# A change to a kernel

A Trainium2 kernel in raw Bass. Each change is traced through the code before it is run; then its result is given, and at the end why.

## The inputs

From the reference program:

~~~python
D_MODEL = 1024
BATCH = 1
SEQ = 256
DEPTH = 1
EPS = 1e-5
ROPE_THETA = 10000.0
GLA_HEADS = 4
GLA_DK = 64
GLA_DV = 128
GLA_GATE_RANK = 16
GLA_GATE_TEMP = 16.0
GLA_CHUNK = 64
GLA_QK = GLA_HEADS * GLA_DK
GLA_V = GLA_HEADS * GLA_DV
DIL_PAIRS = ((128, 1), (512, 4), (2048, 16))
DIL_GROUPS = 3
DIL_HEADS = 4
DIL_HEAD_DIM = 128
DIL_BLOCK = 128
DIL_W = DIL_GROUPS * DIL_HEADS * DIL_HEAD_DIM
DIL_OUT = DIL_HEADS * DIL_HEAD_DIM
N_BRANCHES = 2
MEM_LEN = 256
XATTN_HEADS = 4
XATTN_HEAD_DIM = 128
N_EXPERTS = 32
TOP_K = 4
D_FF = D_MODEL
SWIGLU_ALPHA = 1.702
SWIGLU_LIMIT = 7.0
MOE_BLOCK = 256
IN_SIZES = (GLA_QK, GLA_QK, GLA_V, GLA_V, GLA_GATE_RANK, DIL_W, DIL_W, DIL_W)
D_IN = 2 * GLA_QK + 2 * GLA_V + GLA_GATE_RANK + 3 * DIL_W
kernel_name = "hybrid_gla_dilated_moe_block"
~~~

The reference program's inputs, by name, type and shape:

~~~text
x: float32 [1, 256, 1024]
mem: float32 [1, 256, 1024]
positions: int32 [1, 256]
norm1_g: float32 [1, 1024]
w_in: float32 [1, 1024, 6160]
w_gla_a2: float32 [1, 16, 256]
b_gla_a2: float32 [1, 256]
gla_norm_g: float32 [1, 512]
w_branch_gla: float32 [1, 512, 1024]
w_branch_dil: float32 [1, 512, 1024]
w_branch_gate: float32 [1, 1024, 2048]
b_branch_gate: float32 [1, 2048]
w_mix_out: float32 [1, 1024, 1024]
norm2_g: float32 [1, 1024]
mem_norm_g: float32 [1, 1024]
w_xq: float32 [1, 1024, 512]
w_xkv: float32 [1, 1024, 1024]
w_xo: float32 [1, 512, 1024]
norm3_g: float32 [1, 1024]
w_router: float32 [1, 1024, 32]
b_router: float32 [1, 32]
w_gate: float32 [1, 32, 1024, 1024]
b_gate: float32 [1, 32, 1024]
w_up: float32 [1, 32, 1024, 1024]
b_up: float32 [1, 32, 1024]
w_down: float32 [1, 32, 1024, 1024]
b_down: float32 [1, 32, 1024]
final_norm_g: float32 [1024]
~~~

## The kernel

This version passes the check below. Parts that the changes do not touch are left out, as marked.

~~~python
from contextlib import ExitStack
import numpy as np
import concourse.bass as bass
from concourse import mybir
F32 = mybir.dt.float32
F16 = mybir.dt.float16
I32 = mybir.dt.int32
U32 = mybir.dt.uint32
ALU = mybir.AluOpType
ACT = mybir.ActivationFunctionType
AX = mybir.AxisListType.X
P = 128
T = 256
TT = T // P
D = 1024
C = D // P
M = 256
EPS = 1e-5
DK = 64
GH = 4
DH = 128
NG = 3
NH = 4
SUB = 32
NSUB = P // SUB
E = 32
TOPK = 4
SLOTS = 64
EG = 4
GROUPS = E // EG
ROUNDS = T // SLOTS
LIMIT = 7.0
ALPHA = 1.702
NEG = -1.0e30
GLA_SCALE = DK ** -0.5
ATT_SCALE = DH ** -0.5
TWO_PI_HI = 6.28125
TWO_PI_LO = 2 * np.pi - TWO_PI_HI
MAGIC = 12582912.0
UNIT = 4096
NSLOT = 8
EARLY = 3
BANKS = 8
HALVES = ["q_g", "k_g", "v_g0", "v_g1", "r_g0", "r_g1"]
# ... lines 45 to 47 left out
HALF = 2048
WS = 64.0
FILLS = ["vec"] + [f"x_T{i}" for i in range(4)] + ["q_g", "k_g", "alr", "v_g0", "v_g1", "r_g0", "r_g1", "lg"]
# ... lines 51 to 71 left out
LAST_FILL = {k: k for k in HALVES if k in FILLS}
LAST_FILL.update({"gla0": "bg1", "dil0": "bd1", "gla1": "bg3", "dil1": "bd3", "xv1": "xv11", "xo0": "xo01", "xo1": "xo11"})
_N = FILLS.index("f_T0")
BANK = {f: i % BANKS if i < _N else (i - _N) % 4 for i, f in enumerate(FILLS)}
TURN = {f: sum(BANK[e] == BANK[f] for e in FILLS[:i]) for i, f in enumerate(FILLS)}
USES = [sum(BANK[f] == b for f in FILLS) for b in range(BANKS)]
def _program(nc, A, out):
    ctx = ExitStack()
    with ctx:
        def sb(name, shape, dt=F32):
            return ctx.enter_context(nc.sbuf_tensor(name, shape, dt))
        def sem(name):
            return ctx.enter_context(nc.semaphore(name))
# ... lines 85 to 110 left out
        def region(r, at, *shape):
            n = int(np.prod(shape))
            v = r[:, at:at + n]
            if len(shape) == 1:
                return v
            names = "abcdef"[:len(shape)]
            return v.rearrange(f"p ({' '.join(names)}) -> p {' '.join(names)}",
                               **{k: s for k, s in zip(names[1:], shape[1:])})
# ... lines 119 to 121 left out
        kr = region(ring, at + 3072, NG * 2, 2, T)
        vd = region(ring, at + 6144, TT, NG * NH * DH)
        brows = region(ring, at + 6144, 2, D)
        kS = region(ring, at + 9216, 2, TT, NSUB, P)
        S = region(ring, at + 11264, 2, 9 * P)
        rot = region(ring, at + 11264, 2, 2, T)
        PT = region(ring, at + 13568, 2, NG, 3 * P)
        B = region(ring, at + 13568, 2, T)
# ... lines 130 to 137 left out
        def parts(r, at, chunks):
            return r[:, at:at + chunks * T].bitcast(F16).rearrange("p (k c t) -> p k c t", k=2, c=chunks)
        def paired(u):
            return cut[u % EARLY].rearrange("p k (i c n) -> p k i c n", i=2, c=C)
        def rotary_cut(u, part, i):
            src = raw[u % EARLY].rearrange("p (c i n) -> p c i n", c=2 * C, i=2)
            dst = cut[u % EARLY].rearrange("p k (i c n) -> p k i c n", i=2, c=2 * C)
            return dst[:, part, i], src[:, :, i]
# ... lines 146 to 148 left out
        memx = region(reg_m, 0, TT, D)
# ... lines 150 to 158 left out
        w2 = region(reg_g, 2304, T)
        w_alr = region(reg_g, 2560, C, 16)
# ... lines 161 to 183 left out
        xq = region(reg_l, 0, NH, T)
# ... lines 185 to 189 left out
        pos_i = region(reg_l, 512, T).bitcast(I32)
        invf = region(reg_l, 768, 1)
# ... lines 192 to 195 left out
        idx_f = region(reg_l, 2064, TT, TOPK)
        top = region(reg_l, 2080, TT, 8)
        g4 = region(reg_l, 2096, TT, TOPK)
        logit = region(reg_l, 2112, TT, E)
        pt = [ctx.enter_context(nc.psum_tensor(f"bank{b}", [P, 512], F32)) for b in range(BANKS)]
        ld_x = [sem(f"ld_x{t}") for t in range(TT)]
        ld_mem, ld_small, ld_alr, ld_route, ld_late, ld_brows, consts = (sem(n) for n in
            ("ld_mem", "ld_small", "ld_alr", "ld_route", "ld_late", "ld_brows", "consts"))
        half_ld = [sem(f"half_ld{s}") for s in range(EARLY)]
        w_high, w_low = sem("w_high"), sem("w_low")
        x_high = sem("x_high")
        alr_cut = sem("alr_cut")
        late_ld = [sem(f"late_ld{s}") for s in range(NSLOT)]
        gu_half, dn_half = sem("gu_half"), sem("dn_half")
        full = [sem(f"full{b}") for b in range(BANKS)]
        free = [sem(f"free{b}") for b in range(BANKS)]
        dve_chain, act_chain, pool_chain = sem("dve_chain"), sem("act_chain"), sem("pool_chain")
        norm_ss, norm_xn = sem("norm_ss"), sem("norm_xn")
# ... lines 214 to 230 left out
        def take(eng, name):
            eng.wait_ge(full[BANK[name]], TURN[name] + 1)
            return pt[BANK[name]]
        def emptied(eng, name):
            eng.wait_ge(free[BANK[name]], TURN[name] + 1)
        def chain(eng, s):
            count = [0]
            def link(ins):
                count[0] += 1
                ins.then_inc(s, 1)
                eng.wait_ge(s, count[0])
            return link
        def bc(ap, n):
            return ap.unsqueeze(2).to_broadcast([ap.shape[0], ap.shape[1], n])
        def mid(ap, n):
            return ap.unsqueeze(1).to_broadcast([ap.shape[0], n, ap.shape[1]])
        OFF_QG, OFF_VG, OFF_RG, OFF_AL, OFF_QD = 0, 512, 1024, 1536, 1552
        w_in = A["w_in"][0].rearrange("(c p) n -> p c n", p=P)
# ... lines 249 to 253 left out
        SRC = {"q_g": w_in[:, :, OFF_QG:OFF_QG + 256], "k_g": w_in[:, :, OFF_QG + 256:OFF_VG]}
# ... lines 255 to 270 left out
        def expert_groups(eng, body):
            with eng.Fori(0, GROUPS) as n:
                body(n, n)
            eng.wait_ge(over_ready, 1)
            more = eng.value_load(over[0:1, 0:1], min_val=0, max_val=1)
            with eng.If(more > 0):
                with eng.Fori(1, ROUNDS) as r:
                    if eng.engine == nc.vector.engine:
                        next_round(eng, r)
                    with eng.Fori(0, GROUPS) as n:
                        body(n, r * GROUPS + n)
                eng.nop()
        @block.sync
        def _(sp):
            xt_src = A["x"][0].rearrange("(t p) d -> p t d", p=P)
            for t in range(TT):
                sp.dma_start(h[:, t, :], xt_src[:, t, :]).then_inc(ld_x[t], 16)
            for u, name in enumerate(HALVES):
                if u >= EARLY:
                    sp.wait_ge(w_low, u - EARLY + 1)
                sp.dma_start(raw[u % EARLY].rearrange("p (c n) -> p c n", n=SRC[name].shape[2]), SRC[name])\
                    .then_inc(half_ld[u % EARLY], 16)
            mats = [A[k][0].rearrange("e (p c) n -> e p (c n)", c=C) for k in ("w_gate", "w_up", "w_down")]
            ORDER = ((0, 0), (1, 0), (0, 1), (1, 1), (2, 0), (2, 1))
            def load(v, e, m, half):
                s = v % NSLOT
                src = mats[m][bass.ds(e, 1), :, half * UNIT:(half + 1) * UNIT]
                sp.dma_start(slot[s], src.rearrange("e p n -> p (e n)")).then_inc(late_ld[s], 16)
            per = 6 * EG
            LEFT = (gu_half, gu_half, h_full, h_full, dn_half, y_full)
            def slot_left(v, e0):
                sp.wait_ge(LEFT[(v - NSLOT) % 6], e0 + ((v - NSLOT) // 6 + 1))
            for v in range(per):
                if v == 0:
                    sp.wait_ge(w_low, len(HALVES))
                elif v == 1:
                    take(sp, "xo11")
                elif v == EARLY:
                    take(sp, "pv1")
                elif v >= NSLOT:
                    slot_left(v, 0)
                load(v, v // 6, *ORDER[v % 6])
            def body(n, k):
                for v in range(per):
                    slot_left(v, k * EG)
                    load(v, n * EG + v // 6, *ORDER[v % 6])
            with sp.Fori(1, GROUPS) as n:
                body(n, n)
            sp.wait_ge(over_ready, 1)
            more = sp.value_load(over[0:1, 0:1], min_val=0, max_val=1)
            with sp.If(more > 0):
                with sp.Fori(1, ROUNDS) as r:
                    with sp.Fori(0, GROUPS) as n:
                        body(n, r * GROUPS + n)
                sp.nop()
            for t in range(TT):
                sp.wait_ge(fin_ready, t + 1)
                sp.dma_start(out[0, t * P:(t + 1) * P, :], out_sb[:, t, :]).then_inc(stored, 16)
            sp.wait_ge(stored, 16 * TT)
        SMALL = 16 * 9
        @block.gpsimd
        def _(pool):
            link = chain(pool, pool_chain)
            roots = [0]
            def root(a, b):
                roots[0] += 1
                pool.wait_ge(root_asked, roots[0])
                pool.tensor_tensor(st[:, a:b], st[:, a:b], neg_half[:, 0:b - a], ALU.pow).then_inc(root_done, 1)
            link(pool.memset(ident[:], 0.0))
            pool.affine_select(out=ident[:], in_=ident[:], compare_op=ALU.not_equal, fill=1.0, base=0,
                               pattern=[[-1, P]], channel_multiplier=1).then_inc(consts, 1)
            link(pool.memset(neg_half[:], -0.5))
            root(0, 2)
            link(pool.memset(tri16[:], 1.0 / 16))
            pool.affine_select(out=tri16[:], in_=tri16[:], compare_op=ALU.is_ge, fill=0.0, base=0,
                               pattern=[[1, P]], channel_multiplier=-1).then_inc(consts, 1)
            link(pool.memset(tri_s[:], 1.0))
            pool.affine_select(out=tri_s[:], in_=tri_s[:], compare_op=ALU.is_gt, fill=0.0, base=0,
                               pattern=[[1, P]], channel_multiplier=-1).then_inc(consts, 1)
            pool.memset(ones[:], 1.0).then_inc(consts, 1)
            pool.memset(alr[0:32, :], 1.0).then_inc(consts, 1)
            pool.memset(kS, 0.0).then_inc(consts, 1)
            pool.iota(iota_s[:], pattern=[[1, SLOTS]], base=0, channel_multiplier=0,
                      allow_small_or_imprecise_dtypes=True).then_inc(consts, 1)
            pool.iota(iota_e[:], pattern=[[1, E]], base=0, channel_multiplier=0,
                      allow_small_or_imprecise_dtypes=True).then_inc(consts, 1)
            pool.iota(diff_i, pattern=[[1, P]], base=T, channel_multiplier=-1).then_inc(consts, 1)
            pool.dma_start(w_rt[:], A["w_router"][0].rearrange("(p c) e -> p c e", c=C)).then_inc(ld_route, 16)
            pool.dma_start(b_rt[:], A["b_router"]).then_inc(ld_route, 16)
            pool.dma_start(g3[:], A["norm3_g"][0].rearrange("(p c) -> p c", c=C)).then_inc(ld_route, 16)
            link(pool.memset(masks[:, 0:2, :], 0.0))
            pool.affine_select(out=masks[:, 0, :], in_=masks[:, 0, :], compare_op=ALU.is_ge, fill=NEG, base=0,
                               pattern=[[1, P]], channel_multiplier=-1).then_inc(masks_ready, 1)
            pool.wait_ge(mod_ready, 1)
            for m in (1, 3, 5):
                pool.affine_select(out=masks[:, m, :], in_=masks[:, m, :], compare_op=ALU.is_ge, fill=NEG,
                                   base=0, pattern=[[-1, P]], channel_multiplier=1).then_inc(masks_ready, 1)
            root(2, 4)
            root(8, 12)
            root(12, 16)
            root(4, 6)
            take(pool, "xo11")
            pool.dma_start(b_dn[0:E, :], A["b_down"][0]).then_inc(ld_late, 16)
            pool.dma_start(gfin, A["final_norm_g"].rearrange("(a n) -> a n", a=1).to_broadcast([P, D]))\
                .then_inc(ld_late, 16)
            root(6, 8)
            pool.wait_ge(ld_late, 16 * 2)
            root(56, 57)
            root(58, 59)
        @block.scalar
        def _(act):
            link = chain(act, act_chain)
            for name, at_row, n in (("norm1_g", 0, 8), ("mem_norm_g", 8, 8), ("norm2_g", 16, 8),
                                    ("gla_norm_g", 24, 4), ("b_branch_gate", 28, 16)):
                act.dma_start(rows[at_row:at_row + n, :],
                              A[name][0].rearrange("(c p) -> c p", p=P)).then_inc(ld_small, 16)
            act.dma_start(w2[0:16, :], A["w_gla_a2"][0]).then_inc(ld_small, 16)
            act.dma_start(w2[16:17, :], A["b_gla_a2"]).then_inc(ld_small, 16)
            act.dma_start(invf, A["inv_freq"]).then_inc(ld_small, 16)
            act.dma_start(pos_i, A["positions"].to_broadcast([P, T])).then_inc(ld_small, 16)
            act.dma_start(w_alr, w_in[:, :, OFF_AL:OFF_AL + 16]).then_inc(ld_alr, 16)
            for i, k in enumerate(("b_gate", "b_up")):
                act.dma_start(brows[0:E, i, :], A[k][0]).then_inc(ld_brows, 16)
            act.dma_start(memx, A["mem"][0].rearrange("(t p) d -> p t d", p=P)).then_inc(ld_mem, 16)
            def copy(dst, src):
                return act.activation(dst, src, ACT.Copy)
            def unscaled(dst, src):
                return act.activation(dst, src, ACT.Copy, scale=1 / WS)
            def free_bank(name):
                return free[BANK[name]]
            halves = [0]
            def cut_ahead(name):
                while halves[0] < min(HALVES.index(name) + 3, len(HALVES)):
                    u = halves[0]
                    halves[0] += 1
                    act.wait_ge(half_ld[u % EARLY], 16 * (u // EARLY + 1))
                    if u >= EARLY:
                        take(act, LAST_FILL[HALVES[u - EARLY]])
                    if HALVES[u][:3] in ("q_d", "k_d"):
                        for i in range(2):
                            dst, src = rotary_cut(u, 0, i)
                            ins = act.activation(dst, src, ACT.Copy, scale=WS)
                    else:
                        ins = act.activation(cut[u % EARLY][:, 0, :], raw[u % EARLY], ACT.Copy, scale=WS)
                    ins.then_inc(w_high, 1)
            def high(dst, src, scale):
                act.activation(dst, src, ACT.Copy, scale=scale).then_inc(x_high, 1)
            def high_T(prefix, q, dst, gain):
                b = take(act, f"{prefix}{q}")
                for i in range(2):
                    high(dst[:, 0, 2 * q + i, :], b[:, i * T:(i + 1) * T], gain[:, 2 * q + i:2 * q + i + 1])
            def squares(norm, src, junk, t, part, n):
                act.activation(junk[:, t, part * n:(part + 1) * n], src[:, t, part * n:(part + 1) * n], ACT.Square,
                               accum_out=ssq[:, norm, t, part:part + 1]).then_inc(norm_ss, 1)
            for t in range(TT):
                act.wait_ge(ld_x[t], 16)
                squares(0, h, xn, t, 0, D)
            cut_ahead("q_g")
            emptied(act, "vec")
            for q in range(4):
                high_T("x_T", q, aT, vT[:, 0:8])
            for i in range(2):
                act.wait_ge(trig_in, i + 1)
                act.activation(cs[:, i, :], trig[:, 2, :], ACT.Sin).then_inc(trig_out, 1)
            for name, dst in (("q_g", qg), ("k_g", kg)):
                cut_ahead(name)
                b = take(act, name)
                if name == "q_g":
                    act.wait_ge(trig_in, 2)
                unscaled(dst.rearrange("p a b -> p (a b)"), b[:]).then_inc(free_bank(name), 1)
            act.wait_ge(ld_alr, 16)
            act.activation(w_alr16[:, 0], w_alr, ACT.Copy, scale=WS).then_inc(alr_cut, 1)
            b = take(act, "alr")
            act.wait_ge(consts, 9)
            act.activation(alr[0:16, :], b[0:16, 0:T], ACT.Copy, scale=1 / WS).then_inc(free_bank("alr"), 1)
            act.wait_ge(masks_ready, 1)
            act.wait_ge(mod_ready, 1)
            def two_tiles(b):
                return b[:].rearrange("p (t n) -> p t n", t=TT)
# ... lines 450 to 461 left out
            act.activation(lnz, lnz, ACT.Ln, bias=1.0).then_inc(ln_ready, 1)
            for g in range(NG):
                for a in range(2):
                    cut_ahead(f"q_d{g}{a}")
            b = take(act, "cum")
            copy(B.rearrange("p a b -> p (a b)"), b[:]).then_inc(free_bank("cum"), 1)
            act.wait_ge(anchors, 1)
            for fc in range(2):
                for t in range(TT):
                    cut_ahead(f"k_d{fc}{t}")
                    for i in range(NSUB):
                        a0 = t * P + i * SUB
                        act.activation(qS[:, fc, a0:a0 + SUB], B[:, fc, a0:a0 + SUB], ACT.Exp,
                                       bias=st[:, 16 + fc * 8 + t * 4 + i:17 + fc * 8 + t * 4 + i])
                        act.activation(kS[:, fc, t, i, 0:(i + 1) * SUB], B[:, fc, t * P:t * P + (i + 1) * SUB],
                                       ACT.Exp, scale=-1.0, bias=B[:, fc, a0 + SUB // 2:a0 + SUB // 2 + 1])
                act.activation(kX[:, fc, :], B[:, fc, 0:P], ACT.Exp, scale=-1.0, bias=B[:, fc, P - 1:P])
            act.activation(qX, B[:, :, P:T], ACT.Exp).then_inc(gla_exp, 1)
            act.wait_ge(ld_mem, 16)
            for t in range(TT):
                squares(1, memx, xn, t, 0, D)
            for a in range(2):
                cut_ahead(f"k_d2{a}")
            for g in range(NG):
                for a in range(2):
                    cut_ahead(f"v_d{g}{a}")
                    b = take(act, f"v_d{g}{a}")
                    o = g * 512 + a * 256
                    unscaled(vd[:, :, o:o + 256], two_tiles(b)).then_inc(free_bank(f"v_d{g}{a}"), 1)
# ... lines 491 to 498 left out
            def softmax_exp(hd):
                act.wait_ge(s_ready, hd + 1)
                for t, (c0, c1) in enumerate(((0, 3 * P), (3 * P, 9 * P))):
                    act.activation(S[:, hd % 2, c0:c1], S[:, hd % 2, c0:c1], ACT.Exp, scale=ATT_SCALE,
                                   bias=st[:, 36 + 2 * (hd % 2) + t:37 + 2 * (hd % 2) + t],
                                   accum_out=st[:, 40 + 2 * (hd % 2) + t:41 + 2 * (hd % 2) + t]).then_inc(s_exp, 1)
            def probs_T(hd):
                for g in range(2):
                    b = take(act, f"pt{hd}{g}")
                    copy(PT[:, hd % 2, g, :], b[:, 0:3 * P]).then_inc(free_bank(f"pt{hd}{g}"), 1)
            def branch_gates(q):
                cut_ahead(f"eg{q}")
                b = take(act, f"eg{q}")
                for i in range(2):
                    c = 2 * q + i
                    ins = act.activation(gates[:, c, :], b[:, i * T:(i + 1) * T], ACT.Tanh, scale=0.5 / WS,
                                         bias=vT[:, 28 + c:29 + c])
                ins.then_inc(free_bank(f"eg{q}"), 1)
            def out_T(a):
                b = take(act, f"pv{a}")
                high(odT[:, 0, 2 * a:2 * a + 2, :].rearrange("p a b -> p (a b)"), b[:], 1.0)
# ... lines 520 to 530 left out
            def x_keys(a):
                cut_ahead(f"xk{a}")
                b = take(act, f"xk{a}")
                unscaled(xk[:, 2 * a:2 * a + 2, :].rearrange("p a b -> p (a b)"), b[:])\
                    .then_inc(free_bank(f"xk{a}"), 1)
# ... lines 536 to 553 left out
            for q in range(4):
                high_T("c_T", q, aT, vT[:, 16:24])
            cut_ahead("xv1")
            def x_values(t):
                b = take(act, f"xv1{t}")
                unscaled(xv[:, t, 256:512], b[:, 0:256]).then_inc(free_bank(f"xv1{t}"), 1)
            def x_queries(a):
                cut_ahead(f"xq{a}")
                b = take(act, f"xq{a}")
                unscaled(xq[:, 2 * a:2 * a + 2, :].rearrange("p a b -> p (a b)"), b[:])\
                    .then_inc(free_bank(f"xq{a}"), 1)
            x_values(0)
            x_queries(0)
            x_values(1)
            def x_exp(hd):
                act.wait_ge(xs_max, hd + 1)
                b = pt[BANK[f"xs{hd}"]]
                for t in range(TT):
                    act.activation(xP[:, hd % 2, t, :], b[:, t * M:(t + 1) * M], ACT.Exp, scale=ATT_SCALE,
                                   bias=st[:, 44 + 2 * (hd % 2) + t:45 + 2 * (hd % 2) + t],
                                   accum_out=st[:, 48 + 2 * (hd % 2) + t:49 + 2 * (hd % 2) + t])\
                        .then_inc(xs_exp if t == 0 else free_bank(f"xs{hd}"), 1)
            def x_probs_T(hd):
                b = take(act, f"xt{hd}")
                copy(xPT[:, hd % 2].rearrange("p a b -> p (a b)"), b[:]).then_inc(free_bank(f"xt{hd}"), 1)
            def x_out_T(a):
                b = take(act, f"xpv{a}")
                high(oxT[:, 0, 2 * a:2 * a + 2, :].rearrange("p a b -> p (a b)"), b[:], 1.0)
# ... lines 582 to 592 left out
            for n in range(2):
                for t in range(TT):
                    emptied(act, f"xo{n}{t}")
                    squares(3, h, xn, t, n, 512)
            act.wait_ge(ld_route, 48)
            act.wait_ge(top_ready, 1)
            for t in range(TT):
# ... lines 600 to 626 left out
        LINKS = 2 + 3 * 2 * EG
        def next_round(dve, r):
            dve.wait_ge(round_chain, r)
            dve.tensor_scalar(place, place, -float(SLOTS), None, ALU.add).then_inc(round_chain, 1)
            dve.wait_ge(round_chain, r + 1)
            dve.memset(st[:, 62:63], 0.0)
        @block.vector
        def _(dve):
            link = chain(dve, dve_chain)
            roots = [0]
            def rsqrt_mean(dst, src, n):
                dve.tensor_scalar(dst, src, 1.0 / n, EPS, ALU.mult, ALU.add).then_inc(root_asked, 1)
                roots[0] += 1
                dve.wait_ge(root_done, roots[0])
            def free_bank(name):
                return free[BANK[name]]
            squared, halves, highs = [0], [0], [0]
            def cut_ahead(name):
                while halves[0] < min(HALVES.index(name) + 3, len(HALVES)):
                    u = halves[0]
                    halves[0] += 1
                    dve.wait_ge(w_high, u + 1)
                    if HALVES[u][:3] in ("q_d", "k_d"):
                        for i in range(2):
                            dst, src = rotary_cut(u, 1, i)
                            ins = dve.scalar_tensor_tensor(dst, src, WS, rotary_cut(u, 0, i)[0],
                                                           ALU.mult, ALU.subtract)
                    else:
                        ins = dve.scalar_tensor_tensor(cut[u % EARLY][:, 1, :], raw[u % EARLY], WS,
                                                       cut[u % EARLY][:, 0, :], ALU.mult, ALU.subtract)
                    ins.then_inc(w_low, 1)
            def low(dst, src, scale, hi):
                highs[0] += 1
                dve.wait_ge(x_high, highs[0])
                return dve.scalar_tensor_tensor(dst, src, scale, hi, ALU.mult, ALU.subtract)
            def low_T(prefix, q, dst, gain):
                b = take(dve, f"{prefix}{q}")
                highs[0] += 1
                for i in range(2):
                    c = 2 * q + i
                    highs[0] -= i
                    ins = low(dst[:, 1, c, :], b[:, i * T:(i + 1) * T], gain[:, c:c + 1], dst[:, 0, c, :])
                ins.then_inc(free_bank(f"{prefix}{q}"), 1)
            def normed(norm, nparts, src, dst, at):
                squared[0] += TT * nparts
                dve.wait_ge(norm_ss, squared[0])
                if nparts == 1:
                    rsqrt_mean(st[:, at:at + 2], ssq[:, norm, :, 0], D)
                else:
                    link(dve.reduce_sum(st[:, at:at + 2], ssq[:, norm, :, 0:nparts], AX))
                    rsqrt_mean(st[:, at:at + 2], st[:, at:at + 2], D)
                for t in range(TT):
                    dve.tensor_scalar(dst(t), src(t), st[:, at + t:at + t + 1], None, ALU.mult)\
                        .then_inc(norm_xn, 1)
            normed(0, 1, lambda t: h[:, t, :], lambda t: xn[:, t, :], 0)
            b = take(dve, "vec")
            dve.tensor_copy(vT[:, 0:24], b[:, 0:24])
            dve.tensor_scalar(vT[:, 24:28], b[:, 24:28], 0.5 / WS, None, ALU.mult)
            dve.tensor_scalar(vT[:, 28:44], b[:, 28:44], 0.5, None, ALU.mult).then_inc(free_bank("vec"), 1)
            emptied(dve, "vec")
            cut_ahead("q_g")
            for q in range(4):
                low_T("x_T", q, aT, vT[:, 0:8])
            dve.wait_ge(ld_small, SMALL)
            link(dve.tensor_copy(trig[:, 1, :], pos_i))
            link(dve.tensor_scalar(trig[:, 0, :], trig[:, 1, :], invf, None, ALU.mult))
            for i, phase in enumerate((np.pi / 2, 0.0)):
                link(dve.tensor_scalar(trig[:, 1, :], trig[:, 0, :], float(0.5 / np.pi), float(phase * 0.5 / np.pi),
                                       ALU.mult, ALU.add))
                link(dve.tensor_scalar(trig[:, 1, :], trig[:, 1, :], MAGIC, None, ALU.add))
# ... lines 697 to 707 left out
            dve.scalar_tensor_tensor(w_alr16[:, 1], w_alr, WS, w_alr16[:, 0], ALU.mult, ALU.subtract)\
                .then_inc(alr_cut, 1)
            dve.wait_ge(consts, 9)
            dve.wait_ge(masks_ready, 1)
            for m, d in ((2, 4), (4, 16)):
# ... lines 713 to 729 left out
            dve.scalar_tensor_tensor(la.rearrange("p a b -> p (a b)"), b[:], 0.0,
                                     lnz.rearrange("p a b -> p (a b)"), ALU.min, ALU.subtract)\
                .then_inc(free_bank("lg"), 1)
            def rotary(name, dst, before):
                if before:
                    emptied(dve, before)
                cut_ahead(name)
                b = take(dve, name)
                ps = b[:].rearrange("p (a b) -> p a b", a=2)
                dve.tensor_tensor(rot[:, 0], ps, mid(cs[:, 0, :], 2), ALU.mult)
                link(dve.tensor_tensor(rot[:, 1], ps, mid(cs[:, 1, :], 2), ALU.mult))
                dve.tensor_tensor(dst[:, 0, :], rot[:, 0, 0, :], rot[:, 1, 1, :], ALU.subtract)
                dve.tensor_tensor(dst[:, 1, :], rot[:, 0, 1, :], rot[:, 1, 0, :], ALU.add)\
                    .then_inc(free_bank(name), 1)
# ... lines 744 to 746 left out
            for g in range(NG):
                for a in range(2):
                    rotary(f"q_d{g}{a}", qr[:, 2 * g + a], before)
                    before = f"q_d{g}{a}"
            b = take(dve, "bias")
            dve.tensor_copy(bT[:].rearrange("p a c e -> p (a c e)"), b[:]).then_inc(free_bank("bias"), 1)
            emptied(dve, "cum")
            dve.tensor_scalar(st[:, 16:32].rearrange("p (f i) -> p f i", f=2),
                              B[:, :, SUB // 2::SUB], -1.0, None, ALU.mult).then_inc(anchors, 1)
            for a in range(2):
                rotary(f"k_d0{a}", kr[:, a], before)
                before = f"k_d0{a}"
            dve.wait_ge(gla_exp, 1)
            emptied(dve, "q_g")
            emptied(dve, "k_g")
            dve.scalar_tensor_tensor(qS, qS, 16 * GLA_SCALE, qg, ALU.mult, ALU.mult)
            dve.scalar_tensor_tensor(qX, qX, GLA_SCALE, qg[:, :, P:T], ALU.mult, ALU.mult)
            dve.tensor_tensor(kX, kX, kg[:, :, 0:P], ALU.mult)
            for t in range(TT):
                for i in range(NSUB):
                    n = (i + 1) * SUB
                    ins = dve.tensor_tensor(kS[:, :, t, i, 0:n], kS[:, :, t, i, 0:n], kg[:, :, t * P:t * P + n],
                                            ALU.mult)
            ins.then_inc(gla_qk, 1)
            for g in range(1, NG):
                for a in range(2):
                    rotary(f"k_d{g}{a}", kr[:, 2 * g + a], before)
                    before = f"k_d{g}{a}"
            for hd in range(GH):
                cut_ahead(f"v_d{hd // 2}{hd % 2}")
                b = take(dve, f"gs{hd}")
                dve.tensor_tensor(scT[:, hd, 0:2 * P].rearrange("p (a b) -> p a b", a=2),
                                  b[:, 0:2 * P].rearrange("p (a b) -> p a b", a=2), mid(tri16[:], 2), ALU.mult)
                dve.tensor_copy(scT[:, hd, 2 * P:3 * P], b[:, 2 * P:3 * P]).then_inc(free_bank(f"gs{hd}"), 1)
            normed(1, 1, lambda t: memx[:, t, :], lambda t: memx[:, t, :], 2)
            for q in range(4):
                low_T("m_T", q, memT, vT[:, 8:16])
            for a in range(2):
                cut_ahead(f"v_d2{a}")
            for t in range(TT):
                dve.wait_ge(go_ss, 4 * t + 4)
# ... lines 788 to 815 left out
            def probs(hd):
                i = hd % 2
                dve.wait_ge(s_exp, 2 * hd + 2)
                link(dve.reciprocal(st[:, 40 + 2 * i:42 + 2 * i], st[:, 40 + 2 * i:42 + 2 * i]))
                dve.tensor_scalar(S[:, i, 0:3 * P], S[:, i, 0:3 * P], st[:, 40 + 2 * i:41 + 2 * i], None, ALU.mult)
                dve.tensor_scalar(S[:, i, 3 * P:9 * P], S[:, i, 3 * P:9 * P], st[:, 41 + 2 * i:42 + 2 * i], None,
                                  ALU.mult).then_inc(s_prob, 1)
            def probs_T(hd):
                b = take(dve, f"pt{hd}2")
                dve.tensor_copy(PT[:, hd % 2, 2, :], b[:, 0:3 * P]).then_inc(free_bank(f"pt{hd}2"), 1)
            def out_low(name, dst, a):
                b = take(dve, name)
                low(dst[:, 1, 2 * a:2 * a + 2, :].rearrange("p a b -> p (a b)"), b[:], 1.0,
                    dst[:, 0, 2 * a:2 * a + 2, :].rearrange("p a b -> p (a b)")).then_inc(free_bank(name), 1)
# ... lines 830 to 863 left out
            for q in range(4):
# ... lines 865 to 867 left out
                dve.scalar_tensor_tensor(hh, b[:].rearrange("p (t n) -> p t n", t=TT), 1 / WS, hh, ALU.mult, ALU.add)\
                    .then_inc(free_bank(f"mix{q}"), 1)
            normed(2, 4, lambda t: h[:, t, :], lambda t: xn[:, t, :], 4)
            cut_ahead("xv0")
            for q in range(4):
                low_T("c_T", q, aT, vT[:, 16:24])
            for name in ("xv1", "xq0"):
                cut_ahead(name)
            def x_max(hd):
                i = hd % 2
                b = take(dve, f"xs{hd}")
                m = st[:, 32 + 2 * i:34 + 2 * i]
                link(dve.reduce_max(m, b[:].rearrange("p (a b) -> p a b", a=2), AX))
                dve.tensor_scalar(st[:, 44 + 2 * i:46 + 2 * i], m, -ATT_SCALE, None, ALU.mult)\
                    .then_inc(xs_max, 1)
            def x_prob(hd):
                i = hd % 2
                dve.wait_ge(xs_exp, hd + 1)
                emptied(dve, f"xs{hd}")
                link(dve.reciprocal(st[:, 48 + 2 * i:50 + 2 * i], st[:, 48 + 2 * i:50 + 2 * i]))
                for t in range(TT):
                    ins = dve.tensor_scalar(xP[:, i, t, :], xP[:, i, t, :], st[:, 48 + 2 * i + t:49 + 2 * i + t],
                                            None, ALU.mult)
                ins.then_inc(xs_prob, 1)
            x_max(0)
            x_max(1)
            cut_ahead("xq1")
            for hd in range(NH):
                x_prob(hd)
                if hd + 2 < NH:
                    x_max(hd + 2)
                if hd == 2:
                    out_low("xpv0", oxT, 0)
            out_low("xpv1", oxT, 1)
            for n in range(2):
                cut_ahead(f"xo{n}")
# ... lines 904 to 908 left out
            normed(3, 2, lambda t: h[:, t, :].rearrange("p (q c) -> p c q", c=C), lambda t: f[:, t], 6)
            dve.wait_ge(ld_route, 48)
            for q in range(4):
                b = take(dve, f"f_T{q}")
# ... lines 913 to 945 left out
                def link2(ins):
                    count[0] += 1
                    ins.then_inc(moe_chain, 1)
                    dve.wait_ge(moe_chain, k * LINKS + count[0])
# ... lines 950 to 990 left out
            for t in range(TT):
# ... lines 992 to 995 left out
                if t == 0:
                    dve.wait_ge(ld_late, 16 * 2)
                for i in range(2):
                    ins = dve.scalar_tensor_tensor(out_sb[:, t, i * 512:(i + 1) * 512], pt[4 + 2 * t + i][:], v,
# ... lines 1000 to 1002 left out
        def _(pe):
            mm = pe.matmul
            def fill(name):
                if TURN[name]:
                    pe.wait_ge(free[BANK[name]], TURN[name])
                return pt[BANK[name]]
            def filled(ins, name):
                ins.then_inc(full[BANK[name]], 1)
            def weights(name):
                u = HALVES.index(name)
                pe.wait_ge(w_low, u + 1)
                return cut[u % EARLY].rearrange("p k (c n) -> p k c n", n=SRC[name].shape[2])
            PASSES = ((0, 0), (0, 1), (1, 0))
            def feature_major(name, w, rhs, nk, col=0):
                b = fill(name)
                for i in range(2):
                    o = col + i * P
                    for c in range(nk):
                        for k, (pw, px) in enumerate(PASSES):
                            ins = mm(b[:, i * T:(i + 1) * T], w[:, pw, c, o:o + P], rhs[:, px, c, :],
                                     start=(c == 0 and k == 0), stop=(c == nk - 1 and k == 2))
                filled(ins, name)
            def token_major(name, w, lhs, nk, tiles, n):
                b = fill(name)
                for i, t in enumerate(tiles):
                    for c in range(nk):
                        for k, (pw, px) in enumerate(PASSES):
                            ins = mm(b[:, i * n:(i + 1) * n], lhs[:, px, c, t * P:(t + 1) * P], w[:, pw, c, 0:n],
                                     start=(c == 0 and k == 0), stop=(c == nk - 1 and k == 2))
                filled(ins, name)
            def norm_transposes(prefix, src, count):
                pe.wait_ge(norm_xn, count)
                for q in range(4):
                    b = fill(f"{prefix}{q}")
                    for i in range(2):
                        for t in range(TT):
                            ins = pe.transpose(b[:, i * T + t * P:i * T + (t + 1) * P], src(t, 2 * q + i), ident[:])
                    filled(ins, f"{prefix}{q}")
            pe.wait_ge(consts, 1)
            pe.wait_ge(ld_small, SMALL)
            b = fill("vec")
            filled(pe.transpose(b[:, 0:44], rows[0:44, :], ident[0:44, 0:44]), "vec")
            norm_transposes("x_T", lambda t, c: xn[:, t, c * P:(c + 1) * P], 2)
            for q in range(4):
                emptied(pe, f"x_T{q}")
            for k in ("q_g", "k_g"):
                feature_major(k, weights(k), aT, C)
            pe.wait_ge(consts, 9)
            pe.wait_ge(alr_cut, 2)
            b = fill("alr")
            for c in range(C):
                for k, (pw, px) in enumerate(PASSES):
                    ins = mm(b[0:16, 0:T], w_alr16[:, pw, c, :], aT[:, px, c, :], start=(c == 0 and k == 0),
                             stop=(c == C - 1 and k == 2))
            filled(ins, "alr")
            for k in ("v_g0", "v_g1", "r_g0", "r_g1"):
                token_major(k, weights(k), aT, C, (0, 1), 256)
            b = fill("lg")
            emptied(pe, "alr")
            for t in range(TT):
                ins = mm(b[:, t * T:(t + 1) * T], alr[0:17, t * P:(t + 1) * P], w2[0:17, :], start=True, stop=True)
            filled(ins, "lg")
            def rotary_halves(name):
                pe.wait_ge(w_low, HALVES.index(name) + 1)
                w = paired(HALVES.index(name))
                b = fill(name)
                for i in range(2):
                    for c in range(C):
                        for k, (pw, px) in enumerate(PASSES):
                            ins = mm(b[:, i * T:(i + 1) * T], w[:, pw, i, c, :], aT[:, px, c, :],
                                     start=(c == 0 and k == 0), stop=(c == C - 1 and k == 2))
                filled(ins, name)
            for g in range(NG):
                for a in range(2):
                    rotary_halves(f"q_d{g}{a}")
            pe.wait_ge(ld_brows, 32)
            b = fill("bias")
            for k in range(2):
# ... lines 1081 to 1094 left out
            def v_dil(g, a):
                token_major(f"v_d{g}{a}", weights(f"v_d{g}{a}"), aT, C, (0, 1), 256)
# ... lines 1097 to 1121 left out
                def one(dst, g, t):
                    for j in range(2):
                        ins = mm(dst, qr[hp, 2 * g + a, j, t * P:(t + 1) * P], kr[hp, 2 * g + a, j, 0:(t + 1) * P],
                                 start=(j == 0), stop=(j == 1))
                    return ins
# ... lines 1127 to 1136 left out
            def dil_transposes(hd):
                pe.wait_ge(s_prob, hd + 1)
                for g in range(NG):
                    b = fill(f"pt{hd}{g}")
                    for i, c0 in enumerate((g * P, 3 * P + g * T, 3 * P + g * T + P)):
                        ins = pe.transpose(b[:, i * P:(i + 1) * P], S[:, hd % 2, c0:c0 + P], ident[:])
                    filled(ins, f"pt{hd}{g}")
            def dil_out(a):
                b = fill(f"pv{a}")
                for i in range(2):
                    hd = 2 * a + i
                    for g in range(NG):
                        emptied(pe, f"pt{hd}{g}")
                        mm(b[:, i * T:(i + 1) * T], vd[:, 0, g * 512 + hd * P:g * 512 + (hd + 1) * P],
                           PT[:, i, g, 0:T], start=(g == 0), stop=False)
                    for g in range(NG):
                        ins = mm(b[:, i * T + P:(i + 1) * T], vd[:, 1, g * 512 + hd * P:g * 512 + (hd + 1) * P],
                                 PT[:, i, g, T:3 * P], start=False, stop=(g == NG - 1))
                filled(ins, f"pv{a}")
# ... lines 1156 to 1201 left out
            def x_scores(hd):
                emptied(pe, f"xq{hd // 2}")
                b = fill(f"xs{hd}")
                for t in range(TT):
                    ins = mm(b[:, t * M:(t + 1) * M], xq[:, hd, t * P:(t + 1) * P], xk[:, hd, :], start=True,
                             stop=True)
                filled(ins, f"xs{hd}")
            def x_transposes(hd):
                pe.wait_ge(xs_prob, hd + 1)
                b = fill(f"xt{hd}")
                for s in range(2):
                    for t in range(TT):
                        ins = pe.transpose(b[:, s * T + t * P:s * T + (t + 1) * P],
                                           xP[:, hd % 2, t, s * P:(s + 1) * P], ident[:])
                filled(ins, f"xt{hd}")
            def x_out(a):
                b = fill(f"xpv{a}")
                for i in range(2):
                    hd = 2 * a + i
                    emptied(pe, f"xt{hd}")
                    for s in range(2):
                        ins = mm(b[:, i * T:(i + 1) * T], xv[:, s, hd * P:(hd + 1) * P], xPT[:, i, s, :],
                                 start=(s == 0), stop=(s == 1))
                filled(ins, f"xpv{a}")
# ... lines 1226 to 1252 left out
            norm_transposes("f_T", lambda t, c: f[:, t, c, :], 8)
            pe.wait_ge(ld_route, 48)
            b = fill("rt")
            mm(b[:, 0:TT * E], ones[0:1, :], mid(b_rt[:], TT), start=True, stop=False)
# ... lines 1257 to 1302 left out
                def loaded(v):
                    pe.wait_ge(late_ld[v % NSLOT], k * (16 * per // NSLOT) + 16 * (v // NSLOT + 1))
                    return slot[v % NSLOT].rearrange("p (c n) -> p c n", n=D)
# ... lines 1306 to 1341 left out
            expert_groups(pe, body)
            pe.wait_ge(ld_late, 16 * 2)
            for t in range(TT):
                for n in range(2):
                    mm(acc[t][n][:], gateT[0:E, t * P:(t + 1) * P], b_dn[0:E, n * 512:(n + 1) * 512],
                       start=False, stop=True).then_inc(acc_full, 1)
_INS = ['x', 'mem', 'positions', 'norm1_g', 'w_in', 'w_gla_a2', 'b_gla_a2', 'gla_norm_g', 'w_branch_gla',
# ... lines 1349 to 1351 left out
def kernel(**inputs):
# ... lines 1353 to 1355 left out
    arrays, A = {}, {}
    freq = np.float32(10000.0) ** (-np.arange(64, dtype=np.float32) / np.float32(64))
    inputs["inv_freq"] = np.concatenate([freq, freq]).reshape(128, 1).astype(np.float32)
    for name in _INS + ["inv_freq"]:
        a = np.ascontiguousarray(inputs[name])
        arrays[f"in_{name}"] = a
        A[name] = nc.dram_tensor(f"in_{name}", a.shape, mybir.dt.from_np(a.dtype), kind="ExternalInput").ap()
    out = nc.dram_tensor("out_0", (1, T, D), F32, kind="ExternalOutput").ap()
# ... lines 1364 to 1367 left out
~~~

## The check

Each version is built for the chip and then run in the instruction-level simulator with its race detector on. The run must end, and the outputs must be finite and agree with the reference within bounds. A version can fail by a data race, a semaphore race, a deadlock, NaN or inf, wrong values, a read of memory that it has not written, or a refusal by the build. The simulator fills memory that was never written with NaN and refuses most reads of bytes that still belong to an earlier tile.

## Change 1, to the kernel above

~~~diff
--- before.py
+++ after.py
@@ -199,8 +199,8 @@
         logit = region(reg_l, 2112, TT, E)
         pt = [ctx.enter_context(nc.psum_tensor(f"bank{b}", [P, 512], F32)) for b in range(BANKS)]
         ld_x = [sem(f"ld_x{t}") for t in range(TT)]
-        ld_mem, ld_small, ld_alr, ld_route, ld_late, ld_brows, consts = (sem(n) for n in
-            ("ld_mem", "ld_small", "ld_alr", "ld_route", "ld_late", "ld_brows", "consts"))
+        ld_mem, ld_rows, ld_small, ld_alr, ld_route, ld_late, ld_brows, consts = (sem(n) for n in
+            ("ld_mem", "ld_rows", "ld_small", "ld_alr", "ld_route", "ld_late", "ld_brows", "consts"))
         half_ld = [sem(f"half_ld{s}") for s in range(EARLY)]
         w_high, w_low = sem("w_high"), sem("w_low")
         x_high = sem("x_high")
@@ -327,7 +327,6 @@
                 sp.wait_ge(fin_ready, t + 1)
                 sp.dma_start(out[0, t * P:(t + 1) * P, :], out_sb[:, t, :]).then_inc(stored, 16)
             sp.wait_ge(stored, 16 * TT)
-        SMALL = 16 * 9
         @block.gpsimd
         def _(pool):
             link = chain(pool, pool_chain)
@@ -340,6 +339,11 @@
             pool.affine_select(out=ident[:], in_=ident[:], compare_op=ALU.not_equal, fill=1.0, base=0,
                                pattern=[[-1, P]], channel_multiplier=1).then_inc(consts, 1)
             link(pool.memset(neg_half[:], -0.5))
+            pool.dma_start(w2[0:16, :], A["w_gla_a2"][0]).then_inc(ld_small, 16)
+            pool.dma_start(w2[16:17, :], A["b_gla_a2"]).then_inc(ld_small, 16)
+            pool.dma_start(invf, A["inv_freq"]).then_inc(ld_small, 16)
+            pool.dma_start(pos_i, A["positions"].to_broadcast([P, T])).then_inc(ld_small, 16)
+            pool.dma_start(w_alr, w_in[:, :, OFF_AL:OFF_AL + 16]).then_inc(ld_alr, 16)
             root(0, 2)
             link(pool.memset(tri16[:], 1.0 / 16))
             pool.affine_select(out=tri16[:], in_=tri16[:], compare_op=ALU.is_ge, fill=0.0, base=0,
@@ -355,6 +359,9 @@
             pool.iota(iota_e[:], pattern=[[1, E]], base=0, channel_multiplier=0,
                       allow_small_or_imprecise_dtypes=True).then_inc(consts, 1)
             pool.iota(diff_i, pattern=[[1, P]], base=T, channel_multiplier=-1).then_inc(consts, 1)
+            for i, k in enumerate(("b_gate", "b_up")):
+                pool.dma_start(brows[0:E, i, :], A[k][0]).then_inc(ld_brows, 16)
+            pool.dma_start(memx, A["mem"][0].rearrange("(t p) d -> p t d", p=P)).then_inc(ld_mem, 16)
             pool.dma_start(w_rt[:], A["w_router"][0].rearrange("(p c) e -> p c e", c=C)).then_inc(ld_route, 16)
             pool.dma_start(b_rt[:], A["b_router"]).then_inc(ld_route, 16)
             pool.dma_start(g3[:], A["norm3_g"][0].rearrange("(p c) -> p c", c=C)).then_inc(ld_route, 16)
@@ -383,15 +390,7 @@
             for name, at_row, n in (("norm1_g", 0, 8), ("mem_norm_g", 8, 8), ("norm2_g", 16, 8),
                                     ("gla_norm_g", 24, 4), ("b_branch_gate", 28, 16)):
                 act.dma_start(rows[at_row:at_row + n, :],
-                              A[name][0].rearrange("(c p) -> c p", p=P)).then_inc(ld_small, 16)
-            act.dma_start(w2[0:16, :], A["w_gla_a2"][0]).then_inc(ld_small, 16)
-            act.dma_start(w2[16:17, :], A["b_gla_a2"]).then_inc(ld_small, 16)
-            act.dma_start(invf, A["inv_freq"]).then_inc(ld_small, 16)
-            act.dma_start(pos_i, A["positions"].to_broadcast([P, T])).then_inc(ld_small, 16)
-            act.dma_start(w_alr, w_in[:, :, OFF_AL:OFF_AL + 16]).then_inc(ld_alr, 16)
-            for i, k in enumerate(("b_gate", "b_up")):
-                act.dma_start(brows[0:E, i, :], A[k][0]).then_inc(ld_brows, 16)
-            act.dma_start(memx, A["mem"][0].rearrange("(t p) d -> p t d", p=P)).then_inc(ld_mem, 16)
+                              A[name][0].rearrange("(c p) -> c p", p=P)).then_inc(ld_rows, 16)
             def copy(dst, src):
                 return act.activation(dst, src, ACT.Copy)
             def unscaled(dst, src):
@@ -399,8 +398,8 @@
             def free_bank(name):
                 return free[BANK[name]]
             halves = [0]
-            def cut_ahead(name):
-                while halves[0] < min(HALVES.index(name) + 3, len(HALVES)):
+            def cut_ahead(name, ahead=2):
+                while halves[0] < min(HALVES.index(name) + ahead + 1, len(HALVES)):
                     u = halves[0]
                     halves[0] += 1
                     act.wait_ge(half_ld[u % EARLY], 16 * (u // EARLY + 1))
@@ -425,10 +424,11 @@
             for t in range(TT):
                 act.wait_ge(ld_x[t], 16)
                 squares(0, h, xn, t, 0, D)
-            cut_ahead("q_g")
+            cut_ahead("q_g", 0)
             emptied(act, "vec")
             for q in range(4):
                 high_T("x_T", q, aT, vT[:, 0:8])
+            cut_ahead("q_g")
             for i in range(2):
                 act.wait_ge(trig_in, i + 1)
                 act.activation(cs[:, i, :], trig[:, 2, :], ACT.Sin).then_inc(trig_out, 1)
@@ -468,7 +468,8 @@
             act.wait_ge(anchors, 1)
             for fc in range(2):
                 for t in range(TT):
-                    cut_ahead(f"k_d{fc}{t}")
+                    if not (fc and t):
+                        cut_ahead(f"k_d{fc}{t}")
                     for i in range(NSUB):
                         a0 = t * P + i * SUB
                         act.activation(qS[:, fc, a0:a0 + SUB], B[:, fc, a0:a0 + SUB], ACT.Exp,
@@ -478,10 +479,10 @@
                 act.activation(kX[:, fc, :], B[:, fc, 0:P], ACT.Exp, scale=-1.0, bias=B[:, fc, P - 1:P])
             act.activation(qX, B[:, :, P:T], ACT.Exp).then_inc(gla_exp, 1)
             act.wait_ge(ld_mem, 16)
-            for t in range(TT):
+            for t, name in enumerate(("k_d11", "k_d20")):
+                cut_ahead(name)
                 squares(1, memx, xn, t, 0, D)
-            for a in range(2):
-                cut_ahead(f"k_d2{a}")
+            cut_ahead("k_d21")
             for g in range(NG):
                 for a in range(2):
                     cut_ahead(f"v_d{g}{a}")
@@ -558,10 +559,10 @@
                 b = take(act, f"xv1{t}")
                 unscaled(xv[:, t, 256:512], b[:, 0:256]).then_inc(free_bank(f"xv1{t}"), 1)
             def x_queries(a):
-                cut_ahead(f"xq{a}")
                 b = take(act, f"xq{a}")
                 unscaled(xq[:, 2 * a:2 * a + 2, :].rearrange("p a b -> p (a b)"), b[:])\
                     .then_inc(free_bank(f"xq{a}"), 1)
+                cut_ahead(f"xq{a}")
             x_values(0)
             x_queries(0)
             x_values(1)
@@ -641,8 +642,8 @@
             def free_bank(name):
                 return free[BANK[name]]
             squared, halves, highs = [0], [0], [0]
-            def cut_ahead(name):
-                while halves[0] < min(HALVES.index(name) + 3, len(HALVES)):
+            def cut_ahead(name, ahead=2):
+                while halves[0] < min(HALVES.index(name) + ahead + 1, len(HALVES)):
                     u = halves[0]
                     halves[0] += 1
                     dve.wait_ge(w_high, u + 1)
@@ -684,10 +685,11 @@
             dve.tensor_scalar(vT[:, 24:28], b[:, 24:28], 0.5 / WS, None, ALU.mult)
             dve.tensor_scalar(vT[:, 28:44], b[:, 28:44], 0.5, None, ALU.mult).then_inc(free_bank("vec"), 1)
             emptied(dve, "vec")
-            cut_ahead("q_g")
+            cut_ahead("q_g", 0)
             for q in range(4):
                 low_T("x_T", q, aT, vT[:, 0:8])
-            dve.wait_ge(ld_small, SMALL)
+            cut_ahead("q_g")
+            dve.wait_ge(ld_small, 16 * 4)
             link(dve.tensor_copy(trig[:, 1, :], pos_i))
             link(dve.tensor_scalar(trig[:, 0, :], trig[:, 1, :], invf, None, ALU.mult))
             for i, phase in enumerate((np.pi / 2, 0.0)):
@@ -753,9 +755,13 @@
             emptied(dve, "cum")
             dve.tensor_scalar(st[:, 16:32].rearrange("p (f i) -> p f i", f=2),
                               B[:, :, SUB // 2::SUB], -1.0, None, ALU.mult).then_inc(anchors, 1)
-            for a in range(2):
-                rotary(f"k_d0{a}", kr[:, a], before)
-                before = f"k_d0{a}"
+            def rotary_keys(g, before):
+                for a in range(2):
+                    rotary(f"k_d{g}{a}", kr[:, 2 * g + a], before)
+                    before = f"k_d{g}{a}"
+                return before
+            before = rotary_keys(0, before)
+            before = rotary_keys(1, before)
             dve.wait_ge(gla_exp, 1)
             emptied(dve, "q_g")
             emptied(dve, "k_g")
@@ -768,17 +774,14 @@
                     ins = dve.tensor_tensor(kS[:, :, t, i, 0:n], kS[:, :, t, i, 0:n], kg[:, :, t * P:t * P + n],
                                             ALU.mult)
             ins.then_inc(gla_qk, 1)
-            for g in range(1, NG):
-                for a in range(2):
-                    rotary(f"k_d{g}{a}", kr[:, 2 * g + a], before)
-                    before = f"k_d{g}{a}"
+            rotary_keys(2, before)
+            normed(1, 1, lambda t: memx[:, t, :], lambda t: memx[:, t, :], 2)
             for hd in range(GH):
                 cut_ahead(f"v_d{hd // 2}{hd % 2}")
                 b = take(dve, f"gs{hd}")
                 dve.tensor_tensor(scT[:, hd, 0:2 * P].rearrange("p (a b) -> p a b", a=2),
                                   b[:, 0:2 * P].rearrange("p (a b) -> p a b", a=2), mid(tri16[:], 2), ALU.mult)
                 dve.tensor_copy(scT[:, hd, 2 * P:3 * P], b[:, 2 * P:3 * P]).then_inc(free_bank(f"gs{hd}"), 1)
-            normed(1, 1, lambda t: memx[:, t, :], lambda t: memx[:, t, :], 2)
             for q in range(4):
                 low_T("m_T", q, memT, vT[:, 8:16])
             for a in range(2):
@@ -871,8 +874,7 @@
             cut_ahead("xv0")
             for q in range(4):
                 low_T("c_T", q, aT, vT[:, 16:24])
-            for name in ("xv1", "xq0"):
-                cut_ahead(name)
+            cut_ahead("xv1")
             def x_max(hd):
                 i = hd % 2
                 b = take(dve, f"xs{hd}")
@@ -891,9 +893,11 @@
                 ins.then_inc(xs_prob, 1)
             x_max(0)
             x_max(1)
-            cut_ahead("xq1")
+            cut_ahead("xq0")
             for hd in range(NH):
                 x_prob(hd)
+                if hd == 0:
+                    cut_ahead("xq1")
                 if hd + 2 < NH:
                     x_max(hd + 2)
                 if hd == 2:
@@ -1039,7 +1043,7 @@
                             ins = pe.transpose(b[:, i * T + t * P:i * T + (t + 1) * P], src(t, 2 * q + i), ident[:])
                     filled(ins, f"{prefix}{q}")
             pe.wait_ge(consts, 1)
-            pe.wait_ge(ld_small, SMALL)
+            pe.wait_ge(ld_rows, 16 * 5)
             b = fill("vec")
             filled(pe.transpose(b[:, 0:44], rows[0:44, :], ident[0:44, 0:44]), "vec")
             norm_transposes("x_T", lambda t, c: xn[:, t, c * P:(c + 1) * P], 2)
@@ -1058,6 +1062,7 @@
             for k in ("v_g0", "v_g1", "r_g0", "r_g1"):
                 token_major(k, weights(k), aT, C, (0, 1), 256)
             b = fill("lg")
+            pe.wait_ge(ld_small, 16 * 4)
             emptied(pe, "alr")
             for t in range(TT):
                 ins = mm(b[:, t * T:(t + 1) * T], alr[0:17, t * P:(t + 1) * P], w2[0:17, :], start=True, stop=True)
~~~

### Trace

1. Hunks in order.
 - New semaphore `ld_rows`; `SMALL` removed.
 - Pool now issues the `w2` (two), `invf`, `pos_i` and `w_alr` loads before `root(0, 2)`, and the `brows` and `memx` loads after the iotas. ACT loses these and keeps five `rows` loads, now on `ld_rows`.
 - `cut_ahead` gains `ahead=2` on ACT and DVE. The first call becomes `("q_g", 0)`, with a full call after the x_T work.
 - ACT: the `k_d11` cut leaves the exp loop. It and `k_d20` interleave with the `memx` squares, and `k_d21` follows.
 - ACT `x_queries`: the cut moves after the bank read.
 - DVE: waits `ld_small` 64; `k_d1` rotaries move ahead of the `gla_exp` wait; `normed(1, ...)` moves ahead of the `gs` loop; `xq0` and `xq1` cuts move later.
 - PE: waits `ld_rows` 80 at the start, and `ld_small` 64 before the `lg` matmuls.

2. Load counts. `ld_rows` gets 5 × 16 = 80 and PE waits `16 * 5`. `ld_small` gets w2 twice, invf and pos_i, so 64; DVE and PE both wait `16 * 4`. Each wait needs the full sum, so partial increments of several DMAs cannot satisfy it early. `ld_alr` 16, `ld_brows` 32 and `ld_mem` 16 keep one total each.

3. Who reads what? `rows` is read by the PE transpose after 80. `pos_i` and `invf` are read by DVE after `dve.wait_ge(ld_small, 16 * 4)`. `w2[0:17]` is read by PE in `lg`, and the new wait stands before that matmul. `w_alr` is read by ACT after `act.wait_ge(ld_alr, 16)`. DVE's read of `w_alr` sits just after left-out lines, but `w_alr16[:, 0]` must already be ordered there by ACT's `alr_cut`. `brows` is read after `pe.wait_ge(ld_brows, 32)`; `memx` after `act.wait_ge(ld_mem, 16)`, then by DVE through `norm_ss`. All closed on the printed lines apart from that one DVE wait.

4. Are the pool DMAs legal? They are plain copies of DRAM to SBUF with no transpose. The Trainium skill's DMA page lets GpSimd issue plain copies. `pos_i` is bitcast to I32 as before. `w_alr` has 16-element runs, 128 × 8 = 1024 of them, spread over engines. The pool issues the small loads before `root(0, 2)`, so they do not depend on `root_asked`. DVE meets its `ld_small` wait after that root anyway. The later loads follow `root(0, 2)`, which needs DVE's first `root_asked`, itself needing only `ld_x` and ACT squares. No loop back.

5. Could a load now land late over something else? The destinations are the same bytes, and nothing new writes them before their waits. `brows` covers ring offsets 6144 to 8192. Pool's `kS` memset starts at 9216, so it is disjoint. `vd` shares those bytes, but is written by ACT only after later fills. `xq` covers `pos_i` (reg_l 512 to 768), but DVE's read precedes `trig_in`, on which ACT waits.

6. First cuts. ACT cuts u=0, `w_high` 1; DVE cuts u=0, `w_low` 1. ACT then does four `high_T`, DVE four `low_T`. In `low_T`, `highs` reaches start+2 for both i, so DVE reads an x_T bank after both ACT reads of it. Then both cut u=1 and u=2, which need only `half_ld`. PE's `k_g` waits `w_low` 2, reached after x_T. SP's load of u=3 waits `w_low` 1. PE needs x_T emptied before `q_g`, and neither engine waits on `q_g` before that. Closed.

7. Middle cuts. Indices: q_d21 = 11, k_d00 = 12, k_d01 = 13, k_d10 = 14, k_d11 = 15, k_d20 = 16, k_d21 = 17, v_d00 = 18. In the exp loop ACT cuts 14 (needs q_d21 full), 15 (k_d00 full) and 16 (k_d01 full). With `not (fc and t)` false at (1,1), cut 17 waits until after `gla_exp`.
 DVE: `rotary("k_d00")` needs `w_high` 15, `k_d01` needs 16, `k_d10` needs 17, and `k_d11` needs 18. The last is ACT's cut 17, past `gla_exp` and `ld_mem`. Does ACT wait on DVE in between? It waits on `anchors`, sent before any k_d rotary, and on k_d10 full, for which PE needs `w_low` 15 (DVE cut 14, done in `k_d00`). SP's load of u=17 needs `w_low` 15 as well. No cycle.

8. Does PE fill `k_d11` before waiting for `gla_qk`? DVE now takes `k_d11` before it sends `gla_qk`. The PE lines in that span are partly left out. In the old code ACT's cut 17 waited for `k_d10` full before `gla_exp`, so `k_d10` certainly precedes the wait. For `k_d11` no printed line settles it; its weights need `w_low` 16, given by DVE in `k_d01`. This remains unproven rather than a finding.

9. Memory of early `k_d1`. `kr[:, 2:4]` covers ring 4096 to 5120 and `rot` 11264 to 12288. ACT is still reading `B` at 13568 to 14080 and writing `kS` at 9216 to 11264. All disjoint. The places of `qS`, `kX`, `qg` and `kg` are left out. `qS` and `kX` remained PE operands while the old code wrote `kr[:, 2:4]`, which argues against overlap for those two.

10. Rest of k_d. DVE sends `gla_qk`, then `k_d20` cuts 18: ACT's `cut_ahead("k_d20")` waits k_d11 full, after the t=0 squares. `k_d21` cuts 19, where ACT waits k_d20 full. PE's k_d20 needs `w_low` 17, already given. ACT has issued both squares by then, so `normed(1)` gets `norm_ss`. The pool's second root call is `root(2, 4)`, still matching DVE's second `rsqrt_mean`; the go statistics come after. `norm_xn` still reaches 4. Moving it before the `gs` takes adds waits only on ACT squares and pool, and neither depends on `gs`.

11. `squares(1, memx, xn, ...)` writes junk to `xn` as before, long after x_T was emptied. `memx` is scaled in place after both squares. Closed.

12. Cross-attention. `cut_ahead("xv1")` cuts through `xq1` on both engines, so PE's xq0 and xq1 weights are ready. ACT `x_queries(0)`: take xq0, free, then cut xo0 after xv11 is full. The old code waited for xv11 before freeing xq0, so PE does not need that free to fill xv11. DVE: x_max(0), x_max(1), cut xo0, x_prob(0), cut xo1, x_max(2). The xo1 cut needs ACT's `x_queries(1)`, which now first takes xq1. The old DVE waited for that cut before `x_prob(0)`, so ACT's place for it cannot lie behind `x_probs_T(0)`. `x_prob(0)` needs only `x_exp(0)`. `xs2` needs xq1 emptied in any case, before `x_max(2)`. SP's final `w_low` count is still `len(HALVES)`. The exact place of `x_queries(1)` is left out, but both plausible places, before or after `x_exp(0)`, work if PE fills xq1 without needing xs0 freed later.

13. Cut reuse: ACT writes `cut[u % 3]` only after `take(act, LAST_FILL[...])`, and DVE after `w_high`. The moved calls keep both guards, so no WAR race appears.

14. Weighing: no fault stands on printed lines. The riskiest new access is DVE's `k_d11` take before `gla_qk`; ACT's cut 17 after `gla_exp`, with no DVE wait between, closes the visible part. The residual risk is a hidden PE ordering, which would deadlock. The forecast is a pass.

Verdict before the run: it passes the check (chance of passing: 84 in 100).

### Result

The version passed the check.

## Why change 1 passed

A near version failed with a semaphore race:

~~~text
SemaphoreRace: DVE (I-1145) waits for semaphore $104 ld_small >= 48, which can be met by Pool (I-432) (incremented it to 16), Pool (I-433) (incremented it to 32), Pool (I-434) (incremented it to 48) and also by Pool (I-433) (incremented it to 32), Pool (I-434) (incremented it to 48), Pool (I-435) (incremented it to 64): on hardware the wait may pass after either.
~~~

From that version to this one:

~~~diff
--- before.py
+++ after.py
@@ -690,5 +690,5 @@
                 low_T("x_T", q, aT, vT[:, 0:8])
             cut_ahead("q_g")
-            dve.wait_ge(ld_small, 16 * 3)
+            dve.wait_ge(ld_small, 16 * 4)
             link(dve.tensor_copy(trig[:, 1, :], pos_i))
             link(dve.tensor_scalar(trig[:, 0, :], trig[:, 1, :], invf, None, ALU.mult))
@@ -1063,5 +1063,5 @@
                 token_major(k, weights(k), aT, C, (0, 1), 256)
             b = fill("lg")
-            pe.wait_ge(ld_small, 16 * 3)
+            pe.wait_ge(ld_small, 16 * 4)
             emptied(pe, "alr")
             for t in range(TT):
~~~

The change splits one counted wait into several. Four Pool loads now increment `ld_small` by 16 each: two into `w2`, then `invf` and `pos_i`. The five `rows` loads moved to `ld_rows`. The place that could most easily break is the threshold of the two readers. Both `dve.wait_ge(ld_small, 16 * 4)`, before DVE reads `pos_i` and `invf`, and `pe.wait_ge(ld_small, 16 * 4)`, before the `lg` matmuls read `w2[0:17, :]`, demand 64. That is the full sum, so only all four completions can meet it.

The near version waited for `16 * 3` in both places. Its message names the DVE wait for 48: I-432, I-433 and I-434 can meet it, and so can I-433, I-434 and I-435. With four equal increments in flight, 48 does not say which load is missing. It could be `pos_i`, which DVE reads next. The PE wait has the same count, though the message does not name it.

The rule comes from the message, and the Trainium skill's DMA page supports it: nothing orders DMAs across the 16 engines, and with a shared semaphore other DMAs' engine completions can fill the count. `pe.wait_ge(ld_rows, 16 * 5)` is likewise the full 80.

On a chip. No chip run of this version is shown, and a pass in the simulator leaves that open.

The trace in hindsight. The forecast was right. Step 2 decided it: it recounted 64 and 80 and said each wait "needs the full sum, so partial increments of several DMAs cannot satisfy it early", which is the near version's fault. Step 3 placed each read of `pos_i`, `invf` and `w2` behind such a wait.

Step 3's DVE read of `w_alr`, step 8's order of `k_d11` against `gla_qk`, step 9's places of `qS` and `kX`, and step 12's place of `x_queries(1)` rested on left-out lines or inference. The pass settles for the simulator the doubts of steps 8 and 12 about a deadlock, and shows no race at the accesses of steps 3 and 9.

To carry over. When loads are moved between queues and a shared load semaphore is split, recount the increments left on each semaphore and check that every wait counts each increment that is ordered neither after the wait nor after the increments it counts, since a count that leaves such an increment out does not tell which DMA has landed.
